# A change to a kernel

A Trainium2 kernel in raw Bass for eight cores. Each change is traced through the code before it is run; then its result is given, and at the end why.

## The inputs

From the reference program:

~~~python
D_MODEL = 1024
BATCH = 1
SEQ = 16384
DEPTH = 1
DEC_BATCH = 2
DEC_SEQ = 8192
PAST_LEN = 128
N_GROUPS = 3
WINDOWS = (128, 512, 2048)
DILATIONS = (1, 4, 16)
HEADS_PER_GROUP = 8
HEAD_DIM = 64
ATTN_WIDTH = HEADS_PER_GROUP * HEAD_DIM
QKV_WIDTH = N_GROUPS * ATTN_WIDTH
CONV_WIDTH = 512
CONV_K = 3
N_BRANCH = 2
IN_WIDTH = 3 * QKV_WIDTH + ATTN_WIDTH + 4 * CONV_WIDTH + N_BRANCH * D_MODEL
RMS_EPS = 1e-6
NEG_BIG = -1e30
kernel_name = "hybrid_dilated_attn_shortconv_encoder"
def setup_inputs(seed: int = 0) -> dict:
    key = jax.random.key(seed)
    ks = jax.random.split(key, 10)
    f32 = jnp.float32
    x_prompt = jax.random.normal(ks[0], (BATCH, SEQ, D_MODEL), f32)
    x_sample = jax.random.normal(ks[1], (DEC_BATCH, DEC_SEQ, D_MODEL), f32)
    norm_g = 1.0 + 0.02 * jax.random.normal(ks[2], (DEPTH, D_MODEL), f32)
    w_in = jax.random.normal(ks[3], (DEPTH, D_MODEL, IN_WIDTH), f32) * D_MODEL ** -0.5
    b_gate = 0.01 * jax.random.normal(ks[4], (DEPTH, N_BRANCH * D_MODEL), f32)
    conv_w = jax.random.normal(ks[5], (DEPTH, CONV_K, CONV_WIDTH), f32) * CONV_K ** -0.5
    w_attn_out = jax.random.normal(ks[6], (DEPTH, ATTN_WIDTH, D_MODEL), f32) * ATTN_WIDTH ** -0.5
    w_conv_out = jax.random.normal(ks[7], (DEPTH, CONV_WIDTH, D_MODEL), f32) * CONV_WIDTH ** -0.5
    w_o = jax.random.normal(ks[8], (DEPTH, D_MODEL, D_MODEL), f32) * D_MODEL ** -0.5
    final_g = 1.0 + 0.02 * jax.random.normal(ks[9], (D_MODEL,), f32)
    return {"x_prompt": x_prompt, "x_sample": x_sample, "norm_g": norm_g, "w_in": w_in,
            "b_gate": b_gate, "conv_w": conv_w, "w_attn_out": w_attn_out,
            "w_conv_out": w_conv_out, "w_o": w_o, "final_g": final_g}
~~~

## The kernel

This version passes the check below. Parts that the changes do not touch are left out, as marked.

~~~python
import numpy as np
import ml_dtypes
import concourse.bass as bass
import concourse.mybir as mybir
from concourse.bass_utils import run_bass_kernel_spmd
F32 = mybir.dt.float32
BF16 = mybir.dt.bfloat16
AF = mybir.ActivationFunctionType
ALU = mybir.AluOpType
NCORES = 8
D = 1024
INW = 9216
TOK_CORE = 4096
NHALF = 2
NOWN = 2048
XROWS = 6144
OWN0 = 1024
EPS = 1e-6
DIL = (1, 4, 16)
C_Q, C_K, C_V, C_ZA, C_HC, C_GB, C_GC, C_ZB, C_G = 0, 1536, 3072, 4608, 5120, 5632, 6144, 6656, 7168
X_BYTES = 84224
NT = XROWS // 128
NWS = 8
EMBED_WAIT = ("pe", "act", "dve", "pool")
VB_T = 192
def _slopes():
    n = 24
    s = 2.0 ** (-8.0 * np.arange(1, n + 1) / n)
    return s.astype(np.float32).reshape(3, 8)
def _etab():
    sl = _slopes()
    out = np.zeros((24, 128, 256), np.float32)
    off = np.arange(128).astype(np.int64)
    for t, base in enumerate((-64, 64)):
        ad = np.abs((off[:, None] + base) - off[None, :])
        valid = ad <= 64
        for g in range(3):
            for h in range(8):
                e = np.exp((-sl[g, h] * DIL[g]) * ad.astype(np.float32)).astype(np.float32)
                out[g * 8 + h, :, t * 128:(t + 1) * 128] = np.where(valid, e, 0.0)
    return out.astype(ml_dtypes.bfloat16)
def _patterns():
    idx = np.arange(128)
    p = np.zeros((128, 2, 64), np.float32)
    p[:, 0, :] = (idx < 64)[:, None]
    p[:, 1, :] = (idx >= 64)[:, None]
    return p.astype(ml_dtypes.bfloat16).reshape(128, 128)
class Res:
    __slots__ = ("ready", "free", "name")
    def __init__(self, name=""):
        self.ready = {}
        self.free = {}
        self.name = name
def _merge(dst, src):
    for k, v in src.items():
        if dst.get(k, 0) < v:
            dst[k] = v
class Eng:
    def __init__(self, name, semname, is_pe=False):
        self.name = name
        self.semname = semname
        self.count = 0
        self.waited = {}
        self.prog = []
        self.is_pe = is_pe
class View:
    def __init__(self, ap2d):
        self.t = ap2d.tensor
        self.off = ap2d.offset
        self.ps = ap2d.ap[0][0]
        self.w = ap2d.ap[1][1]
        self.base = ap2d
    def ap(self, col, dims, p0=0, npart=128):
        return bass.AP(self.t, self.off + p0 * self.ps + col, [[self.ps, npart]] + [list(d) for d in dims])
    def cols(self, c0, n, p0=0, npart=128):
        return self.ap(c0, [[1, n]], p0, npart)
class Builder:
    def __init__(self):
        self.nc = bass.Bass("TRN2", target_bir_lowering=False)
        self.engs = {
            "pe": Eng("pe", "s_pe", True),
            "act": Eng("act", "s_act"),
            "dve": Eng("dve", "s_dve"),
            "pool": Eng("pool", "s_pool"),
            "sp": Eng("sp", "s_sp"),
        }
        self.dma_counts = {}
        self.epoch = {}
        self.semnames = ["s_pe", "s_act", "s_dve", "s_pool"]
    def _waits(self, E, reads, writes, noepoch):
        waits = {} if (noepoch or E.is_pe) else dict(self.epoch)
        for r in reads:
            _merge(waits, r.ready)
# ... lines 94 to 104 left out
    def op(self, eng, fn, reads=(), writes=(), signal=True, noepoch=False):
        E = self.engs[eng]
        wl = self._waits(E, reads, writes, noepoch)
        tok = None
        if signal:
            E.count += 1
            tok = (E.semname, E.count)
        E.prog.append((wl, fn, tok, 1))
        if tok:
            for r in reads:
                if r.free.get(tok[0], 0) < tok[1]:
                    r.free[tok[0]] = tok[1]
            for w in writes:
                if w.ready.get(tok[0], 0) < tok[1]:
                    w.ready[tok[0]] = tok[1]
        return tok
    def pe_group(self, fns, reads=(), writes=()):
        E = self.engs["pe"]
        wl = self._waits(E, reads, writes, False)
        E.count += 1
        tok = (E.semname, E.count)
        n = len(fns)
        for i, fn in enumerate(fns):
            E.prog.append((wl if i == 0 else [], fn, tok if i == n - 1 else None, 1))
        for r in reads:
            if r.free.get(tok[0], 0) < tok[1]:
                r.free[tok[0]] = tok[1]
        for w in writes:
            if w.ready.get(tok[0], 0) < tok[1]:
                w.ready[tok[0]] = tok[1]
        return tok
    def dma(self, queue, semname, out, in_, reads=(), writes=(), noepoch=False):
        E = self.engs[queue]
        wl = self._waits(E, reads, writes, noepoch)
        if semname not in self.dma_counts:
            self.dma_counts[semname] = 0
            self.semnames.append(semname)
        self.dma_counts[semname] += 16
        tok = (semname, self.dma_counts[semname])
        E.prog.append((wl, lambda e: e.dma_start(out=out, in_=in_), tok, 16))
        for r in reads:
            if r.free.get(tok[0], 0) < tok[1]:
                r.free[tok[0]] = tok[1]
        for w in writes:
            if w.ready.get(tok[0], 0) < tok[1]:
                w.ready[tok[0]] = tok[1]
        return tok
    def barrier(self):
        ep = {}
        for k in ("pe", "act", "dve", "pool"):
            E = self.engs[k]
            if E.count:
                ep[E.semname] = E.count
        for s, v in self.dma_counts.items():
            ep[s] = v
        self.epoch = ep
class Buf:
    def __init__(self, view, res):
        self.v = view
        self.r = res
def build_program():
    B = Builder()
    nc = B.nc
    op, pe_group, dma = B.op, B.pe_group, B.dma
    xw = nc.dram_tensor("xw", [XROWS, D], F32, kind="ExternalInput")
    w_in = nc.dram_tensor("w_in", [INW, D], F32, kind="ExternalInput")
    w_ao = nc.dram_tensor("w_ao", [512, D], F32, kind="ExternalInput")
    w_co = nc.dram_tensor("w_co", [512, D], F32, kind="ExternalInput")
    w_o = nc.dram_tensor("w_o", [D, D], F32, kind="ExternalInput")
    gvec = nc.dram_tensor("gvec", [128, D], F32, kind="ExternalInput")
    fgvec = nc.dram_tensor("fgvec", [128, D], F32, kind="ExternalInput")
    cfp_d = nc.dram_tensor("cfp", [128, 32], F32, kind="ExternalInput")
    cbf_d = nc.dram_tensor("cbf", [128, 256], BF16, kind="ExternalInput")
    et_d = nc.dram_tensor("etab", [24 * 128, 256], BF16, kind="ExternalInput")
    y_d = nc.dram_tensor("y", [TOK_CORE, D], F32, kind="ExternalOutput")
    ga_d = nc.dram_tensor("ga_s", [4 * 128, TOK_CORE], BF16)
    gc_d = nc.dram_tensor("gc_s", [4 * 128, TOK_CORE], BF16)
    KOV = (1, 4, 16)
    GORD = (1, 2, 0)
    k_d = [nc.dram_tensor("k_s%d" % g, [128, KOV[g] * 128], BF16) for g in range(3)]
    v_d = [nc.dram_tensor("v_s%d" % g, [128, KOV[g] * VB_T], BF16) for g in range(3)]
    import contextlib
    es = contextlib.ExitStack()
    with es:
        def sb(name, shape, dt):
            return es.enter_context(nc.sbuf_tensor(name, shape, dt))
        WT = XROWS
        hnT_t = sb("hnT", [128, 8 * WT], BF16)
        wbf_t = sb("wbf", [128, NWS * 1024], BF16)
        et_t = sb("et", [128, 2 * 1536], BF16)
        X_t = sb("X", [128, X_BYTES // 2], BF16)
        cf_t = sb("cf", [128, 64], F32)
        stat_t = sb("stat", [128, 32], F32)
        cbf_t = sb("cbfs", [128, 256], BF16)
        patt_t = sb("patt", [128, 128], BF16)
        ps_t = es.enter_context(nc.psum_tensor("ps", [128, 4096], F32))
        sem = {}
        dma_sem_names = (["d_w%d" % i for i in range(NWS)] + ["d_cw%d" % i for i in range(8)]
                         + ["d_e0", "d_e1", "d_c", "d_c2", "d_gb", "d_fg", "d_wao", "d_wco", "d_g31"]
                         + ["d_xa%d" % i for i in range(6)] + ["d_x3%d" % i for i in range(6)] + ["d_y%d" % i for i in range(6)]
                         + ["d_ks%d" % i for i in range(3)] + ["d_vs%d" % i for i in range(3)]
                         + ["d_kl%d" % i for i in range(2)] + ["d_vl%d" % i for i in range(2)]
                         + ["d_ga%d" % i for i in range(2)] + ["d_gc%d" % i for i in range(2)]
                         + ["d_la%d" % i for i in range(2)] + ["d_lc%d" % i for i in range(2)]
                         + ["d_wo%d" % i for i in range(8)])
        for sname in ["s_pe", "s_act", "s_dve", "s_pool"] + dma_sem_names:
            sem[sname] = es.enter_context(nc.semaphore(sname))
        hnT = View(hnT_t[:])
        wbf = View(wbf_t[:])
        etv = View(et_t[:])
        cf = View(cf_t[:])
        stat = View(stat_t[:])
        patc = View(cbf_t[:, 0:128])
        patt = View(patt_t[:])
        ident = View(cbf_t[:, 128:256])
        XG = [Res("x%d" % i) for i in range((X_BYTES + 127) // 128)]
        def xg(boff, nbytes):
            return XG[boff // 128:(boff + nbytes + 127) // 128]
        def xr(boff, nbytes, dt):
            a = X_t[:, boff // 2:(boff + nbytes) // 2]
            if dt == F32:
                a = a.bitcast(F32)
            return View(a)
        def xb(boff, nbytes, dt):
            return Buf(xr(boff, nbytes, dt), xg(boff, nbytes))
        def bank(b, nb=1):
            return View(ps_t[:, 512 * b:512 * (b + nb)])
        def bank_bf(b):
            return View(ps_t[:, 512 * b:512 * (b + 1)].bitcast(BF16))
        R_bank = [Res("bank%d" % i) for i in range(8)]
        R_h = [Res("h%d" % i) for i in range(NT)]
        R_wbf = [Res() for _ in range(NWS)]
        R_et = [Res(), Res()]
        R_const = Res("const")
        R_cbf = Res()
        R_mh = Res()
        R_stat = [Res() for _ in range(8)]
        R_patt = Res()
        R_gad = [[Res() for _ in range(8)] for _ in range(4)]
        R_gcd = [Res() for _ in range(8)]
        R_kd = [Res() for _ in range(3)]
        R_vd = [Res() for _ in range(3)]
        def hres(a, b):
            return R_h[a // 128:(b - 1) // 128 + 1]
        xa = [xb(4096 * i, 4096, F32) for i in range(6)]
        CWX = 24576
        U_ = [xb(40960 + 2176 * i, 2064, F32) for i in range(4)]
        GZ_ = [xb(49664 + 2176 * i, 2056, F32) for i in range(4)]
        hcs_ = [xb(58368 + 2048 * i, 2048, F32) for i in range(2)]
        sz_ = [xb(62464 + 2048 * i, 2048, F32) for i in range(2)]
        ca_ = xb(66560, 2064, F32)
        gcs_ = [xb(68736 + 1152 * i, 1040, BF16) for i in range(2)]
        gb_ = xb(71040, 4096, F32)
        xn_ = [xb(75136 + 2048 * i, 2048, BF16) for i in range(4)] + [Buf(View(et_t[:, 1536:2560]), [R_et[1]])]
        QT0, KT0, VB0 = 0, 4096, 12288
        qt_ = [xb(24576 * i + QT0, 4096, BF16) for i in range(2)]
        kt_ = [xb(24576 * i + KT0, 8192, BF16) for i in range(2)]
        vb_ = [xb(24576 * i + VB0, 12288, BF16) for i in range(2)]
        vb32_ = [xr(24576 * i + VB0, 12288, F32) for i in range(2)]
        ACC0 = 49152
        acc_ = xb(ACC0, 16384, F32)
        pr_ = [xb(65536 + 2048 * i, 2048, BF16) for i in range(3)]
        rsc_ = [xb(71680 + 2048 * i, 2048, F32) for i in range(2)]
        th_ = [xb(75776 + 2048 * i, 2048, F32) for i in range(2)]
        gst_ = [xb(79872 + 1024 * i, 1024, BF16) for i in range(2)]
        wao_ = xb(0, 8192, BF16)
        wco_ = xb(8192, 8192, BF16)
        GA_ = [xb(16384, 4096, BF16), xb(24576, 4096, BF16)]
        GC_ = [xb(20480, 4096, BF16), xb(28672, 4096, BF16)]
        gx_ = [xb(o_, 2048, BF16) for o_ in (45056, 47104, 34816, 32768, 36864, 38912, 40960, 43008)]
        g31_ = xb(81920, 2048, BF16)
        R_jk = Res()
        junk_ = Buf(View(et_t[:, 2048:3072]), [R_jk])
        wo_ = [xb(49152 + 2048 * i, 2048, BF16) for i in range(8)]
        x3_ = [xb(65536 + 4096 * i, 4096, F32) for i in range(4)]
        def hf32(kt):
            a = hnT_t[:, kt * WT + 5120:kt * WT + 6144]
            return View(a.bitcast(F32))
        tga_ = [Buf(hf32(i), [Res()]) for i in range(4)]
        tgc_ = [Buf(hf32(4 + i), [Res()]) for i in range(4)]
        fgV = View(et_t[:, 0:2048].bitcast(F32))
        R_mrg = [[Res() for _ in range(8)] for _ in range(2)]
        def mrg(m, dt_):
            return hnT.cols(dt_ * WT + m * 512, 512)
        CF_HB, CF_CW, CF_FL, CF_BG, CF_MH = 0, 16, 28, 32, 48
        def load_consts():
            op("dve", lambda e: e.memset(cf.cols(CF_MH, 1), -0.5), writes=[R_mh])
            dma("sp", "d_c", View(cbf_t[:]).base, cbf_d.ap(), writes=[R_cbf])
            dma("sp", "d_c2", cf.cols(CF_CW, 32), cfp_d.ap(), writes=[R_const])
            op("dve", lambda e: e.tensor_scalar(out=cf.cols(CF_HB, 16), in0=cf.cols(CF_BG, 16), scalar1=0.5,
                                                scalar2=None, op0=ALU.mult), reads=[R_const], writes=[R_const])
            for k in range(2):
                op("dve", lambda e, k=k: e.tensor_scalar(out=patt.cols(64 * k, 64), in0=patc.cols(64 * k, 64),
                                                         scalar1=cf.cols(CF_FL + 3 * k, 1), scalar2=1.0,
                                                         op0=ALU.mult, op1=ALU.add), reads=[R_const, R_cbf], writes=[R_patt])
        def wload(sname, dst, col, res, after=()):
            dma("pool", sname, dst, bass.AP(w_in, col * D, [[D, 128], [1, D]]), reads=after, writes=res)
        wblocks = []
        for hp in range(4):
            for h in range(NHALF):
                for g in GORD:
                    for c in (C_Q, C_K, C_V):
                        wblocks.append(c + g * 512 + hp * 128)
                wblocks.append(C_ZA + hp * 128)
        for dt_ in range(4):
            wblocks.append(C_G + dt_ * 128)
            if dt_ < 3:
                wblocks.append(C_G + 1024 + dt_ * 128)
        wst = {"issued": 0, "i": 0}
        def wnext(expect_col):
            i = wst["i"]
            assert wblocks[i] == expect_col, (i, wblocks[i], expect_col)
            assert i < wst["issued"] <= i + NWS
            wst["i"] += 1
            return i % NWS
        def wahead(n):
            upto = min(wst["i"] + n, len(wblocks))
            while wst["issued"] < upto:
                i = wst["issued"]
                s = i % NWS
                wload("d_w%d" % s, wbf.cols(s * 1024, 1024), wblocks[i], [R_wbf[s]])
                wst["issued"] += 1
        def w_slot(s):
            return (lambda kt: wbf.cols(s * 1024 + kt * 128, 128)), [R_wbf[s]]
        def w_buf(b):
            return (lambda kt: b.v.cols(kt * 128, 128)), b.r
        def act_copy(out, in_, reads, writes):
            return op("act", lambda e: e.activation(out=out, in_=in_, func=AF.Copy), reads=reads, writes=writes)
        def dve_copy(out, in_, reads, writes):
            return op("dve", lambda e: e.tensor_copy(out=out, in_=in_), reads=reads, writes=writes)
        def proj_fm(bk, w, t0, n, c0=0):
            wf, wr = w
            bv = bank(bk)
            fns = []
            for kt in range(8):
                fns.append(lambda e, kt=kt: e.matmul(bv.cols(c0, n), lhsT=wf(kt), rhs=hnT.cols(kt * WT + t0, n),
                                                     start=(kt == 0), stop=(kt == 7)))
            return pe_group(fns, reads=wr + hres(t0, t0 + n), writes=[R_bank[bk]])
        stat_ctr = {"i": 0}
        def rms_stat(src, src_res, junk=junk_, eng="pool"):
# ... lines 345 to 357 left out
        def p1_stages(i, ti):
# ... lines 359 to 362 left out
            def L():
                dma("sp", xsem, xt.v.base, bass.AP(xw, ti * 128 * D, [[D, 128], [1, D]]),
                    writes=xt.r)
            def S():
                st["rstd"], st["rs"] = rms_stat(xt.v.base, xt.r, xn)
            def N():
                rstd, rs = st["rstd"], st["rs"]
                op("dve", lambda e: e.scalar_tensor_tensor(out=xn.v.base, in0=xt.v.base, scalar=rstd,
                                                           in1=gb_.v.base, op0=ALU.mult, op1=ALU.mult),
                   reads=xt.r + [rs] + R_gb, writes=xn.r)
            def T():
                pb = bank_bf(bk)
                fns = []
                for kt in range(8):
                    fns.append(lambda e, kt=kt: e.transpose(out=pb.cols(kt * 128, 128),
                                                            in_=xn.v.cols(kt * 128, 128), identity=ident.base))
                pe_group(fns, reads=xn.r + [R_cbf], writes=[R_bank[bk]])
            def E():
                cp = dve_copy if (i < 5 and i % 2) else act_copy
                cp(hnT.ap(ti * 128, [[WT, 8], [1, 128]]), bank_bf(bk).ap(0, [[128, 8], [1, 128]]),
                   [R_bank[bk]], [R_h[ti]])
            return [(0, 0, L), (3, 1, S), (3.7, 2, N), (5.3, 3, T), (5.4, 4, E)]
        order = [8, 9, 10, 11, 7] + list(range(12, 41)) + list(range(0, 7)) + list(range(41, 48))
# ... lines 386 to 396 left out
        def p1_until(t):
            while p1pos["i"] < len(p1ev) and p1ev[p1pos["i"]][0] <= t:
                p1ev[p1pos["i"]][3]()
                p1pos["i"] += 1
# ... lines 401 to 406 left out
        def conv_wload(ct, after=(), js=(0, 1, 2, 3)):
            for j in js:
                c = (C_HC, C_GC, C_ZB, C_GB)[j]
                sname, b = cwb[4 * ct + j]
                wload(sname, b.v.base, c + ct * 128, b.r, after)
        aring = {"i": 0}
        def abank():
            aring["i"] += 1
            return aring["i"] % 6
        cstep = {"i": 0}
        stores = []
        def conv_step(ct, c, mid=None, mid2=None):
            k = cstep["i"] % 2
            cstep["i"] += 1
# ... lines 421 to 423 left out
            def edge(tok, ucol):
                be = abank()
                proj_fm(be, w_hc, tok, 1, 0)
                proj_fm(be, w_gc, tok, 1, 1)
                act_copy(hcs.v.cols(0, 1), bank(be).cols(0, 1), [R_bank[be]], hcs.r)
                op("dve", lambda e: e.tensor_tensor(out=U.v.cols(ucol, 1), in0=bank(be).cols(1, 1),
                                                    in1=hcs.v.cols(0, 1), op=ALU.mult),
                   reads=[R_bank[be]] + hcs.r, writes=U.r)
# ... lines 432 to 449 left out
            if c == 7:
                edge(OWN0 + TOK_CORE, 514)
            a0 = 1 if c == 0 else 0
            n = 513 - a0 if c == 7 else 512 - a0
            cw0, cw1, cw2 = (cf.cols(CF_CW + ct * 3 + k_, 1) for k_ in range(3))
            cav = ca.v.cols(0, n)
            op("dve", lambda e: e.tensor_scalar(out=cav, in0=U.v.cols(a0 + 1, n), scalar1=cw1, scalar2=None, op0=ALU.mult),
               reads=U.r + [R_const], writes=ca.r)
            op("dve", lambda e: e.scalar_tensor_tensor(out=cav, in0=U.v.cols(a0, n), scalar=cw0, in1=cav,
# ... lines 459 to 463 left out
            if c < 7:
                dve_copy(U.v.cols(0, 2), U.v.cols(512, 2), U.r, U.r)
                dve_copy(GZ.v.cols(0, 1), GZ.v.cols(512, 1), GZ.r, GZ.r)
            o0 = 512 * c - 1 + a0
            stores.append(lambda: dma("sp", "d_gc%d" % k, bass.AP(gc_d, ct * 128 * TOK_CORE + o0, [[TOK_CORE, 128], [1, n]]),
                                      gcs.v.cols(0, n), reads=gcs.r, writes=R_gcd[max(c - 1, 0):c + 1]))
        LS, SS, NS, TS, ES = range(5)
        def pipe(events):
            for (st_, i) in events:
                first[i][st_]()
        pipe([(LS, 0)])
        conv_wload(0, (), (0,))
        load_consts()
        dma("sp", "d_gb", gb_.v.base, bass.AP(gvec, 0, [[D, 128], [1, D]]), writes=R_gb)
        pipe([(LS, i) for i in range(1, 6)])
        pipe([(SS, 0), (SS, 1), (NS, 0), (TS, 0)])
# ... lines 480 to 501 left out
                        continue
                    conv_step(ct, c)
                    stepi += 1
                    p1_until(21.5 + (stepi - 8) * 1.3)
                    stores.pop(0)()
                if sc == 3 and ct == 0:
                    wahead(3)
                if sc == 3 and ct == 1:
                    wahead(4)
        stores.pop(0)()
        p1_until(1e9)
        KTN = (17, 20, 32)
        pbank = {"i": 0}
        pb_ring = {"r": (0, 1, 4, 5)}
        def next_pbank():
            pbank["i"] += 1
            r = pb_ring["r"]
            return r[pbank["i"] % len(r)]
        units = [(hp, h, g) for hp in range(4) for h in range(NHALF) for g in GORD]
        def k_start(g, h):
            return OWN0 + NOWN * h - 64 * DIL[g]
        def proj_pieces(u, sq, sk, sv):
            hp, h, g = units[u]
            par = u % 2
            d = DIL[g]
            qt, kt, vb = qt_[par], kt_[par], vb_[par]
            nt, nov = KTN[g], KOV[g]
            nload = nov if h else 0
            pieces = []
            def vsub(t0, n):
                return xg(24576 * par + VB0 + t0 * 2 * VB_T, n * 2 * VB_T)
            def ksub(t0, n):
                return xg(24576 * par + KT0 + t0 * 256, n * 256)
            def start_piece():
                if nload:
                    dma("sp", "d_kl%d" % par, kt.v.cols(0, nload * 128), k_d[g].ap(), reads=[R_kd[g]], writes=ksub(0, nload))
                    dma("sp", "d_vl%d" % par, vb.v.cols(0, nload * VB_T), v_d[g].ap(), reads=[R_vd[g]], writes=vsub(0, nload))
                op("dve", lambda e: e.memset(vb32_[par].ap(32 + nload * VB_T // 2, [[VB_T // 2, nt - nload], [1, 32]]),
                                             1.0019378662109375), writes=vsub(nload, nt - nload))
                e0 = nt - nov if h else 0
                op("dve", lambda e: e.tensor_copy(out=vb.v.ap(64 + VB_T * e0, [[VB_T, nov], [1, 64]]),
                                                  in_=patt.ap(64 * h, [[0, nov], [1, 64]])),
                   reads=[R_patt], writes=vsub(e0, nov))
            pieces.append((0, start_piece))
            def permuted(dst, c, per):
                if g == 0:
                    return dst.v.ap(512 * c, [[1, 512]]), [[1, 512]]
                if g == 1:
                    return (dst.v.ap(128 * c, [[512, 4], [1, 128]]) if per else dst.v.ap(512 * c, [[128, 4], [1, 128]]),
                            [[1, 4], [4, 128]])
                return dst.v.ap(2048 * (c // 4) + 32 * (c % 4), [[128, 16], [1, 32]]), [[1, 16], [16, 32]]
            for c in range(4):
                def qpiece(c=c):
                    bk = next_pbank()
                    proj_fm(bk, w_slot(sq), OWN0 + NOWN * h + 512 * c, 512)
                    o, idims = permuted(qt, c, True)
                    act_copy(o, bank(bk).ap(0, idims), [R_bank[bk]], qt.r)
                pieces.append((512, qpiece))
            ks = k_start(g, h)
            def kpiece(c, n=512):
                def run():
                    bk = next_pbank()
                    off = c if g == 0 else 512 * c
                    proj_fm(bk, w_slot(sk), ks + off, n)
                    if g == 0:
                        o, idims = kt.v.ap(off, [[1, n]]), [[1, n]]
                    else:
                        o, idims = permuted(kt, c, False)
                    act_copy(o, bank(bk).ap(0, idims), [R_bank[bk]], kt.r)
                return run
            def vpiece(t0, n):
                def run():
                    bk = next_pbank()
                    bv = bank(bk)
                    fns = []
                    lo, hi = 10 ** 9, 0
                    wf, wr = w_slot(sv)
                    for tt in range(n):
                        t = t0 + tt
                        if g == 0:
                            p0 = ks + 128 * t
                        elif g == 1:
                            p0 = ks + 512 * (t // 4) + t % 4
                        else:
                            p0 = ks + 2048 * (t // 16) + t % 16
                        lo, hi = min(lo, p0), max(hi, p0 + 127 * d + 1)
                        for kk in range(8):
                            fns.append(lambda e, tt=tt, kk=kk, p0=p0: e.matmul(
                                bv.cols(tt * 128, 128), lhsT=hnT.ap(kk * WT + p0, [[d, 128]]),
                                rhs=wf(kk), start=(kk == 0), stop=(kk == 7)))
                    pe_group(fns, reads=wr + hres(lo, hi), writes=[R_bank[bk]])
                    dve_copy(vb.v.ap(t0 * VB_T, [[VB_T, n], [128, 2], [1, 64]]),
                             bv.ap(0, [[128, n], [64, 2], [1, 64]]), [R_bank[bk]], vsub(t0, n))
                return run
            if g == 0:
                if h:
                    kl = [(512, kpiece(128 + 512 * c)) for c in range(4)]
                else:
                    kl = [(512, kpiece(512 * c)) for c in range(4)] + [(128, kpiece(2048, 128))]
            else:
                kl = [(512, kpiece(c)) for c in range(nload // 4, nt // 4)]
            vl = [(128 * min(4, nt - t0), vpiece(t0, min(4, nt - t0))) for t0 in range(nload, nt, 4)]
            pieces += kl + vl
            def save_piece():
                t0 = nt - nov
                dma("sp", "d_ks%d" % g, k_d[g].ap(), kt.v.cols(t0 * 128, nov * 128), reads=ksub(t0, nov), writes=[R_kd[g]])
                dma("sp", "d_vs%d" % g, v_d[g].ap(), vb.v.cols(t0 * VB_T, nov * VB_T), reads=vsub(t0, nov), writes=[R_vd[g]])
            if h == 0:
                pieces.append((0, save_piece))
            return pieces
        obank = {"i": 0}
        prc = {"i": 0}
        def acc_res(quad):
            return xg(ACC0 + 2048 * quad, 2048) + xg(ACC0 + 8192 + 2048 * quad, 2048)
        def att_stages(u):
            hp, h, g = units[u]
            par, es_ = u % 2, hp % 2
            qt, kt, vb = qt_[par], kt_[par], vb_[par]
            items = []
            def tiles(quad, bi):
                if g == 0:
                    return 4 * quad + bi, 4 * quad + bi + 1
                if g == 1:
                    return 4 * bi + quad, 4 * (bi + 1) + quad
                return 4 * quad + bi, 16 + 4 * quad + bi
            qj = [(q_, j_) for j_ in range(2) for q_ in range(4)] if g == 1 else [(q_, j_) for q_ in range(4) for j_ in range(2)]
            for quad, j in qj:
                if True:
                    st = {}
                    def stage_a(quad=quad, j=j, st=st):
# ... lines 632 to 635 left out
                        sb_ = 2
                        fns = []
                        ta, tb = tiles(quad, 2 * j), tiles(quad, 2 * j + 1)
                        q0 = (quad * 4 + 2 * j) * 128
                        if g == 2:
                            mms = [(ta[0], 0, 0, 128), (ta[1], 128, 0, 128), (tb[0], 256, 128, 128), (tb[1], 384, 128, 128)]
                        else:
                            assert ta[1] == tb[0]
                            mms = [(ta[0], 0, 0, 128), (ta[1], 128, 0, 256), (tb[1], 384, 128, 128)]
                        for (tk, o, qo, n) in mms:
                            for hh in range(2):
                                bv = bank(sb_ + hh)
                                fns.append(lambda e, tk=tk, o=o, qo=qo, n=n, bv=bv, hh=hh: e.matmul(
                                    bv.cols(o, n), lhsT=kt.v.cols(tk * 128, 128, 64 * hh, 64),
                                    rhs=qt.v.cols(q0 + qo, n, 64 * hh, 64), start=True, stop=True))
                        pe_group(fns, reads=kt.r + qt.r, writes=[R_bank[sb_], R_bank[sb_ + 1]])
                        for hh in range(2):
                            bv = bank(sb_ + hh)
                            pres = xg(65536 + 2048 * pslot + 1024 * hh, 1024)
                            op("act", lambda e, bv=bv, hh=hh: e.activation(
                                out=prv.cols(hh * 512, 512), in_=bv.cols(0, 512), func=AF.Exp, scale=0.125),
                               reads=[R_bank[sb_ + hh]], writes=pres)
                            eoff = es_ * 1536 + (g * 2 + hh) * 256
                            op("dve", lambda e, hh=hh, eoff=eoff: e.tensor_tensor(
# ... lines 660 to 663 left out
                    def stage_b(quad=quad, j=j, st=st):
# ... lines 665 to 667 left out
                        obank["i"] += 1
                        bv = bank(ob)
                        fns = []
                        vres = []
                        for b2 in range(2):
                            for tk in tiles(quad, 2 * j + b2):
                                vres += xg(24576 * par + VB0 + tk * 2 * VB_T, 2 * VB_T)
                        ta, tb = tiles(quad, 2 * j), tiles(quad, 2 * j + 1)
                        if g == 2:
                            mms = [(ta[0], 0, 0, 128, True, False), (ta[1], 128, 0, 128, False, True),
                                   (tb[0], 256, 128, 128, True, False), (tb[1], 384, 128, 128, False, True)]
                        else:
                            mms = [(ta[1], 128, 0, 256, True, False), (ta[0], 0, 0, 128, False, False),
                                   (tb[1], 384, 128, 128, False, True)]
                        for hh in range(2):
                            for (tk, po, oo, n, st_, sp_) in mms:
                                fns.append(lambda e, tk=tk, po=po, oo=oo, n=n, st_=st_, sp_=sp_, hh=hh: e.matmul(
                                    bv.cols(hh * 256 + oo, n), lhsT=vb.v.cols(tk * VB_T + 64 * hh, 128),
                                    rhs=prv.cols(hh * 512 + po, n), start=st_, stop=sp_))
                        pe_group(fns, reads=pr_[pslot].r + vres, writes=[R_bank[ob]])
                        av_ = acc_.v
                        if g == 1:
                            act_copy(av_.ap(quad + 1024 * j, [[NOWN, 2], [4, 256]]), bv.ap(0, [[256, 2], [1, 256]]),
                                     [R_bank[ob]], acc_res(2 * j) + acc_res(2 * j + 1))
                            return
                        if g == 2:
                            av, ares = av_.ap(4 * quad + 2 * j, [[NOWN, 2], [1, 2], [16, 128]]), acc_.r
                            ov = bv.ap(0, [[256, 2], [128, 2], [1, 128]])
                        else:
                            av, ares = av_.ap(512 * quad + 256 * j, [[NOWN, 2], [1, 256]]), acc_res(quad)
                            ov = bv.ap(0, [[256, 2], [1, 256]])
                        op("dve", lambda e: e.tensor_tensor(out=av, in0=ov, in1=av, op=ALU.add),
                           reads=[R_bank[ob]] + ares, writes=ares)
                    items.append((stage_a, stage_b))
            return items
        fin_ctr = {"i": 0}
        def finalize_parts(hp, h, sza, cc):
            k = fin_ctr["i"] % 2
            fin_ctr["i"] += 1
# ... lines 707 to 711 left out
            def part0():
                act_copy(rsc.v.cols(0, 512, 0, 64), accV.cols(ca, 512, 64, 64), ares, rsc.r)
                act_copy(rsc.v.cols(0, 512, 64, 64), accV.cols(cb, 512, 0, 64), ares, rsc.r)
            def recip(q):
                op("dve", lambda e: e.reciprocal(out=rsc.v.cols(256 * q, 256), in_=rsc.v.cols(256 * q, 256)),
                   reads=rsc.r, writes=rsc.r)
            def part1():
                recip(0)
                bk = next_pbank()
                proj_fm(bk, w_slot(sza), OWN0 + NOWN * h + 512 * cc, 512)
                bv = bank(bk)
                op("act", lambda e: e.activation(out=th.v.base, in_=bv.cols(0, 512), func=AF.Tanh, scale=0.5),
                   reads=[R_bank[bk]], writes=th.r)
                op("dve", lambda e: e.scalar_tensor_tensor(out=th.v.base, in0=th.v.base, scalar=1.0,
                                                           in1=bv.cols(0, 512), op0=ALU.add, op1=ALU.mult),
                   reads=[R_bank[bk]] + th.r, writes=th.r)
            def part2():
                recip(1)
            def part3():
                op("dve", lambda e: e.tensor_tensor(out=rsc.v.cols(0, 512, 0, 64), in0=accV.cols(ca, 512, 0, 64),
                                                    in1=rsc.v.cols(0, 512, 0, 64), op=ALU.mult),
                   reads=ares + rsc.r, writes=rsc.r)
                op("dve", lambda e: e.tensor_tensor(out=rsc.v.cols(0, 512, 64, 64), in0=accV.cols(cb, 512, 64, 64),
                                                    in1=rsc.v.cols(0, 512, 64, 64), op=ALU.mult),
                   reads=ares + rsc.r, writes=rsc.r)
                op("dve", lambda e: e.scalar_tensor_tensor(
                    out=gst.v.base, in0=rsc.v.base, scalar=0.5, in1=th.v.base,
                    op0=ALU.mult, op1=ALU.mult),
                   reads=rsc.r + th.r, writes=gst.r)
                dma("sp", "d_ga%d" % k, bass.AP(ga_d, hp * 128 * TOK_CORE + NOWN * h + 512 * cc, [[TOK_CORE, 128], [1, 512]]),
                    gst.v.base, reads=gst.r, writes=[R_gad[hp][4 * h + cc]])
            return [(1, part0), (2, part1), (3, part2), (4, part3)]
        def load_etab(hp):
            es_ = hp % 2
            for g in range(3):
                src = bass.AP(et_d, (g * 8 + 2 * hp) * 128 * 256, [[256, 128], [128 * 256, 2], [1, 256]])
                dma("sp", "d_e%d" % es_, etv.ap(es_ * 1536 + g * 512, [[256, 2], [1, 256]]), src, writes=[R_et[es_]])
        slots = {}
        def take_slots(u):
            hp, h, g = units[u]
            slots[u] = tuple(wnext(c + g * 512 + hp * 128) for c in (C_Q, C_K, C_V))
            if g == 0:
                slots[("za", hp, h)] = wnext(C_ZA + hp * 128)
        def c_weights_1():
            dma("pool", "d_wao", wao_.v.ap(0, [[D, 4], [1, D]]), bass.AP(w_ao, 0, [[D, 128], [128 * D, 4], [1, D]]),
                writes=wao_.r)
            dma("pool", "d_wco", wco_.v.ap(0, [[D, 4], [1, D]]), bass.AP(w_co, 0, [[D, 128], [128 * D, 4], [1, D]]),
                writes=wco_.r)
        def c_weights_2(which):
            for i in which:
                dt_, j = 4 + i // 2, i % 2
                wload("d_cw%d" % i, gx_[i].v.base, C_G + 1024 * j + dt_ * 128, gx_[i].r)
        def c_weights_3(which):
            for dt_ in which:
                dma("pool", "d_wo%d" % dt_, wo_[dt_].v.base, bass.AP(w_o, dt_ * 128 * D, [[D, 128], [1, D]]), writes=wo_[dt_].r)
        def load_chunk(c):
            m = c % 2
            dma("sp", "d_la%d" % m, GA_[m].v.ap(0, [[512, 4], [1, 512]]),
                bass.AP(ga_d, 512 * c, [[TOK_CORE, 128], [128 * TOK_CORE, 4], [1, 512]]),
                reads=[R_gad[hp][c] for hp in range(4)], writes=GA_[m].r)
            dma("sp", "d_lc%d" % m, GC_[m].v.ap(0, [[512, 4], [1, 512]]),
                bass.AP(gc_d, 512 * c, [[TOK_CORE, 128], [128 * TOK_CORE, 4], [1, 512]]),
                reads=[R_gcd[c]], writes=GC_[m].r)
        gw0 = {}
        def gate_w(dt_, j):
            if (dt_, j) == (3, 1):
                return w_buf(g31_)
            if dt_ < 4:
                return w_slot((gw0["i"] + 2 * dt_ + j) % NWS)
            return w_buf(gx_[2 * (dt_ - 4) + j])
        def gate_mm(c, dt_, j, bk):
            k = dt_ % 4
            proj_fm(bk, gate_w(dt_, j), OWN0 + 512 * c, 512)
            t = (tga_, tgc_)[j][k]
            op("act", lambda e: e.activation(
                out=t.v.base, in_=bank(bk).cols(0, 512), func=AF.Tanh,
                bias=cf.cols(CF_HB + 8 * j + dt_, 1), scale=0.5),
               reads=[R_bank[bk], R_const], writes=t.r + R_h[40:48])
        wahead(4)
        take_slots(0)
        load_etab(0)
        for _, p in proj_pieces(0, *slots[0]):
            p()
        fin = []
        gi = [0]
        glast = [0]
        def fin_add(hp, h, cc):
            for part_, (lag, fn) in enumerate(finalize_parts(hp, h, slots[("za", hp, h)], cc)):
                at = gi[0] + lag
                if hp == 3 and h == 1:
                    at = glast[0] + 3 * (cc + 1) + part_
                fin.append((at, part_, fn))
            fin.sort(key=lambda x: x[0])
            fin_run()
        def fin_run():
            while fin and fin[0][0] <= gi[0]:
                fin.pop(0)[2]()
        prev_b = [None]
        nu = len(units)
        for u, (hp, h, g) in enumerate(units):
            if h == 1 and g == GORD[0] and hp + 1 < 4:
                load_etab(hp + 1)
            nxt = []
            wahead(4)
            last_unit = (u + 1 == nu)
            if not last_unit:
                take_slots(u + 1)
                nxt = proj_pieces(u + 1, *slots[u + 1])
            else:
                gw0["i"] = wst["i"]
                wahead(7)
                wload("d_g31", g31_.v.base, C_G + 1024 + 3 * 128, g31_.r)
                for dt_ in range(4):
                    for j in range(2):
                        def gpiece(dt_=dt_, j=j):
                            gate_mm(0, dt_, j, next_pbank())
                        nxt.append((512, gpiece))
            items = att_stages(u)
# ... lines 830 to 833 left out
            def do_b(ib):
                items[ib][1]()
                if g == 0 and ib % 2 == 1 and ib < nit - 1:
                    fin_add(hp, h, ib // 2)
            for i in range(nit):
# ... lines 839 to 853 left out
                gi[0] += 1
            def last_b(items=items, g=g, hp=hp, h=h):
                items[nit - 1][1]()
                if g == 0:
                    fin_add(hp, h, 3)
# ... lines 859 to 887 left out
        def x3_slot(i):
            return (4 + i - 30, x3t_[i - 30]) if i >= 30 else (i % 4, x3_[i % 4])
        def x3_load(i):
            s, x3b = x3_slot(i)
            dma("sp", "d_x3%d" % s, x3b.v.base, bass.AP(xw, (OWN0 + 128 * i) * D, [[D, 128], [1, D]]), writes=x3b.r)
# ... lines 893 to 945 left out
        def out_fin(i):
            rstd, rs = out_st[i]
            s, x3 = x3_slot(i)
            op("dve", lambda e: e.scalar_tensor_tensor(out=x3.v.base, in0=x3.v.base, scalar=rstd,
                                                       in1=fgV.base, op0=ALU.mult, op1=ALU.mult),
               reads=x3.r + [rs] + R_et, writes=x3.r)
            dma("sp", "d_y%d" % s, bass.AP(y_d, 128 * i * D, [[D, 128], [1, D]]), x3.v.base, reads=x3.r)
        done = {"mm": 0, "fin": 0}
        def out_tick(b0):
            i = done["mm"]
            out_mm(i, b0)
            done["mm"] += 1
            if done["fin"] < i:
                out_fin(done["fin"])
                done["fin"] += 1
            if i + 2 < 30:
                x3_load(i + 2)
# ... lines 963 to 1005 left out
        def covering(sname, c):
            return c
        engmap = {"pe": "tensor", "act": "scalar", "dve": "vector", "pool": "gpsimd", "sp": "sync"}
        with nc.Block() as block:
            def make(kind):
                E = B.engs[kind]
# ... lines 1012 to 1041 left out
_CACHE = {}
def _core_layout():
    lay = []
    for c in range(4):
        lay.append((0, 4096 * c, 16384))
    for b in range(2):
        for c in range(2):
            lay.append((1 + b, 4096 * c, 8192))
    return lay
# ... lines 1051 to 1072 left out
    for (sid, t0, S) in lay:
        xs = seqs[sid]
        xwin = np.zeros((XROWS, D), np.float32)
        lo, hi = t0 - 1024, t0 + 5120
# ... lines 1077 to 1092 left out
~~~

## The check

Each version is built for the chip and then run in the instruction-level simulator with its race detector on. The run must end, and the outputs must be finite and agree with the reference within bounds. A version can fail by a data race, a semaphore race, a deadlock, NaN or inf, wrong values, a read of memory that it has not written, or a refusal by the build. The simulator fills memory that was never written with NaN and refuses most reads of bytes that still belong to an earlier tile. The race detector takes semaphore waits and drains, with what follows from them, as order. Queue order serves between TensorE's matmuls and transposes, except in the row-tile case below; on another engine it does not order a compute instruction's write after an earlier compute instruction's read, whatever the distance. It also counts as data races, when nothing orders them, two engines on one PSUM bank and 32-partition quadrant, reads included; two matmuls from different row tiles of one tiling mode into one bank and quadrant; and two Pool instructions in which different Q7 cores both read or both write the same 16 partitions, the cores being counted from each operand's start partition. A wait on an engine's compute instruction covers its earlier compute instructions. Most reads of SBUF or PSUM bytes last written under another tensor's name are refused, padding included.

## Change 1, to the kernel above

~~~diff
--- before.py
+++ after.py
@@ -182,6 +182,7 @@
     KOV = (1, 4, 16)
     GORD = (1, 2, 0)
     k_d = [nc.dram_tensor("k_s%d" % g, [128, KOV[g] * 128], BF16) for g in range(3)]
+    v2_d = nc.dram_tensor("v2_s", [128, 48 * VB_T], BF16)
     v_d = [nc.dram_tensor("v_s%d" % g, [128, KOV[g] * VB_T], BF16) for g in range(3)]
     import contextlib
     es = contextlib.ExitStack()
@@ -200,7 +201,7 @@
         ps_t = es.enter_context(nc.psum_tensor("ps", [128, 4096], F32))
         sem = {}
         dma_sem_names = (["d_w%d" % i for i in range(NWS)] + ["d_cw%d" % i for i in range(8)]
-                         + ["d_e0", "d_e1", "d_c", "d_c2", "d_gb", "d_fg", "d_wao", "d_wco", "d_g31"]
+                         + ["d_e0", "d_e1", "d_c", "d_c2", "d_gb", "d_fg", "d_wao", "d_wco", "d_g31", "d_vs20", "d_vs21"]
                          + ["d_xa%d" % i for i in range(6)] + ["d_x3%d" % i for i in range(6)] + ["d_y%d" % i for i in range(6)]
                          + ["d_ks%d" % i for i in range(3)] + ["d_vs%d" % i for i in range(3)]
                          + ["d_kl%d" % i for i in range(2)] + ["d_vl%d" % i for i in range(2)]
@@ -273,6 +274,10 @@
         GC_ = [xb(20480, 4096, BF16), xb(28672, 4096, BF16)]
         gx_ = [xb(o_, 2048, BF16) for o_ in (45056, 47104, 34816, 32768, 36864, 38912, 40960, 43008)]
         g31_ = xb(81920, 2048, BF16)
+        vst_ = [xb(81920 + 768 * i, 768, BF16) for i in range(2)]
+        vst32 = [xr(81920 + 768 * i, 768, F32) for i in range(2)]
+        R_v2 = Res()
+        vsc = {"i": 0, "pat": None}
         R_jk = Res()
         junk_ = Buf(View(et_t[:, 2048:3072]), [R_jk])
         wo_ = [xb(49152 + 2048 * i, 2048, BF16) for i in range(8)]
@@ -299,12 +304,18 @@
                                                          op0=ALU.mult, op1=ALU.add), reads=[R_const, R_cbf], writes=[R_patt])
         def wload(sname, dst, col, res, after=()):
             dma("pool", sname, dst, bass.AP(w_in, col * D, [[D, 128], [1, D]]), reads=after, writes=res)
+        def unit_blocks(hp, g):
+            o = g * 512 + hp * 128
+            if g < 2:
+                return [C_Q + o, C_K + o, C_V + o]
+            if hp % 2:
+                return [C_Q + o, C_K + o]
+            return [C_Q + o, C_K + o, C_V + o, C_V + o + 128]
         wblocks = []
         for hp in range(4):
             for h in range(NHALF):
                 for g in GORD:
-                    for c in (C_Q, C_K, C_V):
-                        wblocks.append(c + g * 512 + hp * 128)
+                    wblocks += unit_blocks(hp, g)
                 wblocks.append(C_ZA + hp * 128)
         for dt_ in range(4):
             wblocks.append(C_G + dt_ * 128)
@@ -520,7 +531,7 @@
         units = [(hp, h, g) for hp in range(4) for h in range(NHALF) for g in GORD]
         def k_start(g, h):
             return OWN0 + NOWN * h - 64 * DIL[g]
-        def proj_pieces(u, sq, sk, sv):
+        def proj_pieces(u, sq, sk, sv=None, sv2=None):
             hp, h, g = units[u]
             par = u % 2
             d = DIL[g]
@@ -535,7 +546,12 @@
             def start_piece():
                 if nload:
                     dma("sp", "d_kl%d" % par, kt.v.cols(0, nload * 128), k_d[g].ap(), reads=[R_kd[g]], writes=ksub(0, nload))
-                    dma("sp", "d_vl%d" % par, vb.v.cols(0, nload * VB_T), v_d[g].ap(), reads=[R_vd[g]], writes=vsub(0, nload))
+                    if sv is not None:
+                        dma("sp", "d_vl%d" % par, vb.v.cols(0, nload * VB_T), v_d[g].ap(), reads=[R_vd[g]], writes=vsub(0, nload))
+                if sv is None:
+                    dma("sp", "d_vl%d" % par, vb.v.cols(0, nt * VB_T),
+                        bass.AP(v2_d, 16 * h * VB_T, [[48 * VB_T, 128], [1, nt * VB_T]]), reads=[R_v2], writes=vsub(0, nt))
+                    return
                 op("dve", lambda e: e.memset(vb32_[par].ap(32 + nload * VB_T // 2, [[VB_T // 2, nt - nload], [1, 32]]),
                                              1.0019378662109375), writes=vsub(nload, nt - nload))
                 e0 = nt - nov if h else 0
@@ -593,6 +609,45 @@
                     dve_copy(vb.v.ap(t0 * VB_T, [[VB_T, n], [128, 2], [1, 64]]),
                              bv.ap(0, [[128, n], [64, 2], [1, 64]]), [R_bank[bk]], vsub(t0, n))
                 return run
+            def vpair(t0):
+                def run():
+                    bk = next_pbank()
+                    bv = bank(bk)
+                    fns = []
+                    lo, hi = 10 ** 9, 0
+                    s0, s1 = min(sv, sv2), max(sv, sv2)
+                    oa, ob_ = (0, 128) if sv < sv2 else (128, 0)
+                    for tt in range(2):
+                        t = t0 + tt
+                        p0 = ks + 2048 * (t // 16) + t % 16
+                        lo, hi = min(lo, p0), max(hi, p0 + 127 * d + 1)
+                        for kk in range(8):
+                            fns.append(lambda e, tt=tt, kk=kk, p0=p0: e.matmul(
+                                bv.cols(tt * 256, 256), lhsT=hnT.ap(kk * WT + p0, [[d, 128]]),
+                                rhs=wbf.ap(s0 * 1024 + kk * 128, [[(s1 - s0) * 1024, 2], [1, 128]]),
+                                start=(kk == 0), stop=(kk == 7)))
+                    pe_group(fns, reads=[R_wbf[sv], R_wbf[sv2]] + hres(lo, hi), writes=[R_bank[bk]])
+                    dve_copy(vb.v.ap(t0 * VB_T, [[VB_T, 2], [128, 2], [1, 64]]),
+                             bv.ap(oa, [[256, 2], [64, 2], [1, 64]]), [R_bank[bk]], vsub(t0, 2))
+                    k = vsc["i"] % 2
+                    vsc["i"] += 1
+                    vst = vst_[k]
+                    pat = (0 if t0 < 16 else 2) if h == 0 else 1
+                    if vsc["pat"] != (hp, pat):
+                        vsc["pat"] = (hp, pat)
+                        vsc["left"] = 2
+                    if vsc["left"]:
+                        vsc["left"] -= 1
+                        if pat == 2:
+                            op("dve", lambda e: e.memset(vst32[k].ap(32, [[VB_T // 2, 2], [1, 32]]), 1.0019378662109375), writes=vst.r)
+                        else:
+                            op("dve", lambda e: e.tensor_copy(out=vst.v.ap(64, [[VB_T, 2], [1, 64]]),
+                                                              in_=patt.ap(64 * pat, [[0, 2], [1, 64]])), reads=[R_patt], writes=vst.r)
+                    act_copy(vst.v.ap(0, [[VB_T, 2], [128, 2], [1, 64]]), bv.ap(ob_, [[256, 2], [64, 2], [1, 64]]),
+                             [R_bank[bk]], vst.r)
+                    dma("sp", "d_vs2%d" % k, bass.AP(v2_d, (16 * h + t0) * VB_T, [[48 * VB_T, 128], [1, 2 * VB_T]]),
+                        vst.v.cols(0, 2 * VB_T), reads=vst.r, writes=[R_v2])
+                return run
             if g == 0:
                 if h:
                     kl = [(512, kpiece(128 + 512 * c)) for c in range(4)]
@@ -601,11 +656,14 @@
             else:
                 kl = [(512, kpiece(c)) for c in range(nload // 4, nt // 4)]
             vl = [(128 * min(4, nt - t0), vpiece(t0, min(4, nt - t0))) for t0 in range(nload, nt, 4)]
+            if g == 2:
+                vl = [(512, vpair(t0)) for t0 in range(nload, nt, 2)] if sv is not None else []
             pieces += kl + vl
             def save_piece():
                 t0 = nt - nov
                 dma("sp", "d_ks%d" % g, k_d[g].ap(), kt.v.cols(t0 * 128, nov * 128), reads=ksub(t0, nov), writes=[R_kd[g]])
-                dma("sp", "d_vs%d" % g, v_d[g].ap(), vb.v.cols(t0 * VB_T, nov * VB_T), reads=vsub(t0, nov), writes=[R_vd[g]])
+                if sv is not None:
+                    dma("sp", "d_vs%d" % g, v_d[g].ap(), vb.v.cols(t0 * VB_T, nov * VB_T), reads=vsub(t0, nov), writes=[R_vd[g]])
             if h == 0:
                 pieces.append((0, save_piece))
             return pieces
@@ -749,7 +807,7 @@
         slots = {}
         def take_slots(u):
             hp, h, g = units[u]
-            slots[u] = tuple(wnext(c + g * 512 + hp * 128) for c in (C_Q, C_K, C_V))
+            slots[u] = tuple(wnext(col) for col in unit_blocks(hp, g))
             if g == 0:
                 slots[("za", hp, h)] = wnext(C_ZA + hp * 128)
         def c_weights_1():
~~~

### Trace

1. The diff, hunk by hunk.
- New DRAM tensor `v2_d`, [128, 48·192] bf16.
- New semaphores `d_vs20`, `d_vs21`.
- `vst_[i]` and `vst32[i]` at X bytes 81920+768i; `R_v2`; counter `vsc`.
- `unit_blocks`: g=2 takes four weight blocks for even hp and two for odd hp; `wblocks` uses it.
- `proj_pieces` gains optional `sv`, `sv2`.
- `start_piece`: with `sv is None`, all V tiles load from `v2_d` on `d_vl`.
- New `vpair`: 256-column matmuls into a `next_pbank` bank, `dve_copy` to `vb`, `act_copy` to `vst`, DMA to `v2_d`.
- `vl` for g=2 uses `vpair` or is empty.
- `save_piece` stores V only when `sv` exists.
- `take_slots` uses `unit_blocks`.

2. Left out or partly left out: `_waits` (lines 94–104), `make`, lines 830–833 and 839–853. The order in which pieces interleave is not printed.

3. Do the new buffers fit, and who else owns the bytes? `vst_[0]` covers 81920–82688 and `vst_[1]` covers 82688–83456, both below `X_BYTES` 84224. Their granules are 640–645 and 646–651, which are disjoint. `g31_` covers 81920–83968 with the same `XG` resources and loads only in the last unit (hp=3). The last `vpair` runs at hp=2, and `vst.r` carries its DMA reads in `free`. `xn_[3]` (81280–83328) also overlaps, again through the same granules. No allocation grows.

4. Does `wnext` assert? The condition is `i < issued <= i + NWS`. Before the loop, `issued` is 4; `wahead(4)` with i=0 adds nothing, and unit 0 (g=1) takes 0–2.
- u=0: issued=7; unit 1 takes 3, 4, 5, 6, slots 3–6.
- u=1: issued=11; unit 2 takes 7, 8, 9 and za 10.
- u=2: issued=15; unit 3 takes 11–13.
- u=3: issued=18; unit 4 takes 14–17, slots 6, 7, 0, 1.
- u=4: issued=22; unit 5 takes 18–21.
Each take is at most four blocks, so the assertion holds.

5. Is a za slot overwritten early? Za of (0,0) is block 10, slot 2; block 18 reuses slot 2 and is issued at u=4. In the passing code za was block 9 and block 17 was also issued at u=4 (i=16, upto 20 at u=4; upto 16 at u=3). The distance is unchanged. Za of (0,1) is block 21, and block 29 follows: at u=5 i=22 gives 26; u=6 i=25 gives 29, exclusive; u=7 i=27 gives 31. Block 29 is issued at u=7, two units after unit 5, as before. At u=3, blocks 15–17 reuse the slots of 7–9, whose projections were emitted in u=1.

6. The `vpair` matmul operands. For unit 1, sv=5, sv2=6, so s0=5, s1=6, step 1024, oa=0, ob_=128. For unit 4, sv=0, sv2=1. A wrap (sv=7, sv2=0) would give a step of 7168 with oa=128, which still selects correctly. Output `bv.cols(tt * 256, 256)` for tt=0, 1 fills 512 fp32 columns, exactly one bank. The tt=0 group ends at kk=7 before tt=1's `start`. The Trainium skill, "PSUM — Partial Sum Buffer", states that a first matmul clears bits and not data, so columns 0–255 survive.

7. Layout. `C_V + o + 128` is the V block of hp+1 for g=2. With h=0, t0=0..30 writes `v2_d` tiles 0–31; with h=1, t0=16..30 writes tiles 32–47. The loads read tiles 0–31 (h=0) and 16–47 (h=1), all written by the preceding even hp. Middle columns: h=0 has pattern 0 on tiles 0–15 and ones on 16–31; h=1 has pattern 1 on its last 16. This matches `e0` in the passing `start_piece`. `vsc["left"] = 2` refills both k slots after each pattern change, since k alternates. The memset at fp32 column 32, step 96, count 32 covers bf16 columns 64–127 of each tile, and 1.0019378662109375 is 0x3F803F80. The values agree with the old path.

8. DRAM ordering. The load has `reads=[R_v2]`, and every store has `writes=[R_v2]`, so `R_v2.ready` holds the highest count of both `d_vs20` and `d_vs21`. Each store on `d_vs2k` reads `vst_[k]`, which the next `act_copy` into that slot writes. That copy needs `vst.r.free`, so one store per semaphore is in flight, provided writes wait on `free` in the omitted lines. In the `sv is None` path `d_vl` gets one DMA per unit, as before for h=1.

9. Two engines on one bank. In `vpair` the bank has two readers:
`dve_copy(vb..., bv.ap(oa, ...), [R_bank[bk]], vsub(t0, 2))` and
`act_copy(vst..., bv.ap(ob_, ...), [R_bank[bk]], vst.r)`.
Both pass `R_bank[bk]` as a read, and both span 128 partitions, so they share all four quadrants. DVE reads columns 0–127 and 256–383; ACT reads 128–255 and 384–511. The PSUM page states that a ScalarE read and a VectorE read of one bank and quadrant collide even on disjoint columns, and the check counts reads. Is the ACT copy ordered after the DVE copy? The printed `_waits` lines merge `r.ready` for reads. `op` records a read only in `r.free`, so `R_bank[bk].ready` holds the PE token alone. Any order has to come through `vst.r`.

10. Trips of unit 1 (hp=0, h=0, g=2).
- t0=0, k=0: pat=0, left 2→1. The DVE `tensor_copy` writes `vst.r` after `dve_copy` in DVE order. If writes wait on `ready`, `act_copy` waits on that DVE token, which covers the earlier `dve_copy`.
- t0=2, k=1: left 1→0, ordered in the same way.
- t0=4, k=0: `vsc["left"]` is 0 and no DVE write to `vst` is emitted. `vst_[0].r.ready` holds the DVE token from t0=0 and an ACT token; `free` holds `d_vs20` at 16. All of these predate this trip's `dve_copy`. ACT waits on the PE group, its own earlier copy and the old store only, and DVE waits on the same PE group. Both reads of the bank become ready together.
- The same holds for t0=6..14 and t0=20..30, and for t0=20..30 at h=1.

11. Could neighbouring ACT work close the gap? No ACT instruction is emitted between `dve_copy` and `act_copy` inside `run`. Every earlier ACT wait names a DVE token issued before this `dve_copy`, and the DVE copy waits on no token of this `act_copy`, which is emitted later. The contrast in `part1` is plain: ACT reads the bank and writes `th.r`, then DVE reads the bank with `th.r` in its reads, which orders the pair. `vpair` has no such link once `left` reaches 0.

12. Weighing. Space, slot counts, operand shapes, `v2_d` coverage and patterns all close. The remaining fault is the unordered pair of `dve_copy` and `act_copy` reading one PSUM bank in `vpair`, first at unit 1, t0=4. No semaphore chain in the printed lines links them on any schedule, so the forecast is a data race of the PSUM bank-conflict kind, met before any output is compared.

Verdict before the run: it fails with a data race (chance of passing: 6 in 100).

### Result

The version failed with a data race.

~~~text
PsumBankConflict: PSUM bank conflict (core 0): Activation READ(ps) and the earlier DVE READ(ps) both use PSUM bank 1, partitions 0-31, and nothing orders them: the earlier instruction is DVE instruction #334 and engine Activation is only synchronized with DVE instructions through #331.
Prior Instruction I-3515 : DVE TensorCopy wait:S[s_pe]>=221 out=[dt.bfloat16@X_set+19200:[[42112, 128], [192, 2], [128, 2], [1, 64]]] in=[dt.float32@ps_set+512:[[4096, 128], [256, 2], [1, 128]]]  update:S[s_dve]++1
Current Instruction I-1403 : ACT Activation wait:S[d_vs20]>=16 out=[dt.bfloat16@X_set+40960:[[42112, 128], [192, 2], [128, 2], [1, 64]]] in=[dt.float32@ps_set+640:[[4096, 128], [256, 2], [1, 128]], 0, 1, 0] func=ActivationFunctionType.Copy  update:S[s_act]++1
~~~

## Trying a fix

Steps 9 and 10 found this fault. The Activation READ at `ps_set+640` is `act_copy` from `ob_` = 128, and the DVE READ at `ps_set+512` is `dve_copy` from `oa` = 0. DVE instruction #334 must be awaited, yet Activation is synchronized only through #331.

~~~diff
--- before.py
+++ after.py
@@ -645,5 +645,5 @@
                                                               in_=patt.ap(64 * pat, [[0, 2], [1, 64]])), reads=[R_patt], writes=vst.r)
                     act_copy(vst.v.ap(0, [[VB_T, 2], [128, 2], [1, 64]]), bv.ap(ob_, [[256, 2], [64, 2], [1, 64]]),
-                             [R_bank[bk]], vst.r)
+                             [R_bank[bk]] + vsub(t0, 2), vst.r)
                     dma("sp", "d_vs2%d" % k, bass.AP(v2_d, (16 * h + t0) * VB_T, [[48 * VB_T, 128], [1, 2 * VB_T]]),
                         vst.v.cols(0, 2 * VB_T), reads=vst.r, writes=[R_v2])
~~~

`dve_copy` writes `vsub(t0, 2)`, so its token is in those granules' `ready`, and `act_copy` now waits for it on every trip. The added reads also put the ACT token in their `free`, which only makes later writers wait on an instruction emitted earlier, so no cycle arises. No space or semaphore total changes. What remains is a hidden fault in the `v2_d` stores or in the left-out lines; the traced counts and patterns close. Chance of passing: 88 in 100.

The patched version passed the check.

The run confirms that ordering the two copies removes the conflict, and the check found no second fault behind it; the patched version was not run on a chip. The patch cures the fault and keeps the whole change, with ACT still filling `vst`. It gives up the overlap of the two bank reads. The declared read of `vsub(t0, 2)` also makes later writers of those granules wait for the ACT copy, which does not read them.

## Why change 1 failed

The rule comes from the Trainium skill, "PSUM — Partial Sum Buffer": ScalarE and VectorE may not use one bank and quadrant at once, reads and disjoint columns included. Before the change `vpiece` gave the V bank a single reader, `dve_copy`. By that page a chip would be harmed whenever the two reads of `vpair` overlap: status 1004 and mostly wrong data for the readers (not run).

The trace in hindsight. Steps 9 and 10 decided it: they named both readers and the first unordered trip, as the message shows. Step 5 has one false number, "upto 16 at u=3": in the passing code i=13 there, so upto is 17. Block 17 still issues at u=4. Steps 8 and 10 rested on the left-out write branch of `_waits`, and step 5 on the unprinted interleaving; step 11 did not, because `run` emits both copies within one piece. The ACT copy's wait on the old store confirms that writes wait on `free`. A first report at t0=4 fits the order assumed for t0=0 and 2. The patched version keeps the slots, layout and patterns of steps 3–8, so the check found no fault there.

To carry over. When a change splits the evacuation of one PSUM bank between ScalarE and VectorE and both read the same 32-partition quadrant, check on every loop trip that a semaphore orders the two reads, because a tracker that waits only on writers leaves them unordered. An order borrowed from a conditional write disappears on the trips that skip it.
